# A change to a kernel

A Trainium2 kernel in raw Bass. Each change is traced through the code before it is run; then its result is given, and at the end why.

## The inputs

From the reference program:

~~~python
D_MODEL = 1024
BATCH = 1
SEQ = 512
DEPTH = 2
N_MEM = 256
BLOCK_Q = 128
MIX_WIDTH = D_MODEL
MEM_WIDTH = D_MODEL // 4
MAIN_WIDTH = MIX_WIDTH - MEM_WIDTH
MEM_HEADS = 4
MEM_DIM = MEM_WIDTH // MEM_HEADS
MLA_V = 64
MLA_HEADS = MAIN_WIDTH // MLA_V
MLA_NOPE = 64
MLA_ROPE = 32
MLA_QK = MLA_NOPE + MLA_ROPE
Q_LORA = 384
KV_LORA = 256
ROPE_THETA = 10000.0
MAX_POS_OFFSET = 4096
FOX_DIM = 64
FOX_HEADS = MAIN_WIDTH // FOX_DIM
EPS = 1e-6
N_A = (DEPTH + 1) // 2
N_B = DEPTH // 2
A_IN = Q_LORA + KV_LORA + MLA_ROPE + MEM_WIDTH + MIX_WIDTH
B_IN = 3 * MAIN_WIDTH + FOX_HEADS + MEM_WIDTH + MIX_WIDTH
CHUNK = 64
HGRN_BLOCK = 16
SB_BLOCK = 128
N_EVEN = (DEPTH + 1) // 2
N_ODD = DEPTH // 2
A_HEADS = 4
A_DK = 128
A_DV = 128
A_QK = A_HEADS * A_DK
A_V = A_HEADS * A_DV
B_HEADS = 4
B_HD = 128
B_WIDTH = B_HEADS * B_HD
P_EVEN = 2 * A_QK + 2 * A_V + 3 * B_WIDTH
MIX_EVEN = A_V + B_WIDTH
C_HEADS = 8
C_DQK = 64
C_DV = 128
C_QK = C_HEADS * C_DQK
C_V = C_HEADS * C_DV
def setup_inputs(seed=0):
    out = dict(first_inputs(seed))
    for name, value in second_inputs(seed + 1).items():
        if name != "x":
            out[name + "_2"] = value
    return out
def setup_inputs(seed=0):
    import zlib
    import numpy as np
    out = dict(_drawn_inputs(seed))
    spreads = {}
    factors = {'norm_pre': 2.839,
     'norm_post': 4.898,
     'mem_norm': 8.0,
     'q_norm_a': 6.825,
     'kv_norm_a': 4.431,
     'ada_b_2': 2.892,
     'norm_mix_g_2': 8.0,
     'norm_ffn_g_2': 8.0,
     'hgrn_norm_g_2': 8.0,
     'odd_conv_b_2': 64.0,
     'odd_norm_g_2': 64.0,
     'ffn_conv_b_2': 21.402,
     'final_g_2': 8.195,
     'odd_conv_w_2': 5.505}
    for name, (base, spread) in spreads.items():
        noise = np.random.default_rng([zlib.crc32(name.encode()), seed]).standard_normal(out[name].shape)
        drawn = base * np.exp(spread * noise) if base else spread * noise
        out[name] = jnp.asarray(drawn.astype(out[name].dtype))
    for name, factor in factors.items():
        out[name] = (out[name] * factor).astype(out[name].dtype)
    return out
~~~

## The kernel

This version passes the check below. Parts that the changes do not touch are left out, as marked.

~~~python
from contextlib import ExitStack
import numpy as np
import concourse.bass as bass
from concourse import mybir
P = 128
S = 512
NB = S // P
D = 1024
KT = D // P
M = 256
DEPTH = 2
EPS = 1e-6
HEADS = 12
MEM_HEADS = 4
Q_LORA, KV_LORA, ROPE, NOPE = 384, 256, 32, 64
MLA_SCALE = float(NOPE + ROPE) ** -0.5
HD = 64
MAIN = HEADS * HD
FFN = 2816
FT = FFN // P
FFN_PARTS = [(0, 12), (12, 22)]
HG_HEADS = 4
ML_HEADS = 8
RING = 3
SPLIT = 2
# ... lines 26 to 31 stand in the diff
AX_X = mybir.AxisListType.X
F32 = mybir.dt.float32
BF16 = mybir.dt.bfloat16
F32R = mybir.dt.float32r
I32 = mybir.dt.int32
U8 = mybir.dt.uint8
WIDE = [S - P * j for j in range(NB)]
OFF = [0, 512, 896, 1152]
PACK = sum(WIDE)
TRI_BANK = [(0, 0), (1, 0), (2, 0), (2, 256)]
VEC_ROWS = {}
for _tile, _names in enumerate([
        [("c_2", 8), ("norm_pre", 16), ("norm_post", 16), ("mem_norm", 8), ("q_norm_a", 3), ("kv_norm_a", 2),
         ("norm_mix_g_2", 16), ("norm_ffn_g_2", 16), ("hgrn_norm_g_2", 4), ("odd_norm_g_2", 8), ("final_g_2", 8),
         ("odd_conv_b_2", 8), ("hgrn_lb_2", 4)],
        [("ada_b_2", 96), ("odd_conv_w_2", 32)],
        [("ffn_conv_b_2", 44), ("ffn_conv_w_2/0", 66)],
        [("ffn_conv_w_2/1", 66)]]):
    _at = 0
    for _n, _k in _names:
        VEC_ROWS[_n] = (_tile, _at, _k)
        _at += _k
VEC_TILES = 4
SPLIT_AT, _at = {}, 0
for _n, _k in [("mem", 8), ("x_a", 8), ("cq", 3), ("ckv", 2), ("y_a", 8), ("x_b", 8), ("y_b", 8), ("x_even", 8),
               ("y_even", 8), ("x_ffn0", 8), ("ffn0/0", 12), ("ffn0/1", 10), ("x_odd", 8), ("y_odd", 8),
               ("x_ffn1", 8), ("ffn1/0", 12), ("ffn1/1", 10)]:
    SPLIT_AT[_n] = _at
    _at += _k
# ... lines 61 to 63 left out
def constants():
# ... lines 65 to 68 left out
    c[:, C_NINCL:C_NINCL + P] = -(i[None, :] <= i[:, None]).astype(np.float32)
    c[:, C_NONE:C_NONE + P] = -1.0
    c[:, C_CAUSAL:C_CAUSAL + P] = np.where(i[None, :] <= i[:, None], 0.0, -1e30)
    half = ROPE // 2
    for r in range(half):
        c[NOPE + r + half, C_ROT + r] = -1.0
        c[NOPE + r, C_ROT + r + half] = 1.0
    freq = np.float32(10000.0) ** (-np.arange(half, dtype=np.float32) / np.float32(half))
    c[NOPE:NOPE + ROPE, C_FREQ] = np.concatenate([freq, freq])
    m = np.zeros((P, len(HG_LEVELS) + 1, P), np.float32)
    s, t = i[:, None], i[None, :]
    m[:, 0] = s == t
    for n, h in enumerate(HG_LEVELS):
        m[:, n + 1] = (s // (2 * h) == t // (2 * h)) & (s // h % 2 == 0) & (t // h % 2 == 1)
    before = np.where(t <= s, -1e30, 0.0).astype(np.float32)
    return np.concatenate([c, m.reshape(P, -1), before], axis=1)
def weight_plan(a):
    def k8(name, w, lo, hi):
        v = w.rearrange("(t p) n -> p t n", p=P)
        return [(name, v[:, :, c:min(c + CHUNK, hi)], KT, min(CHUNK, hi - c)) for c in range(lo, hi, CHUNK)]
    plan = []
    ada = [("ada", c[1], KT, CHUNK) for l in range(DEPTH) for c in k8("ada", a["ada_w_2"][l], 0, 6 * D)]
    def add(chunks, per=0):
        for n, c in enumerate(chunks):
            plan.append(c)
            for _ in range((n + 1) * per // len(chunks) - n * per // len(chunks)):
                plan.append(ada.pop(0))
    for l in range(DEPTH):
        add(k8(f"mem{l}", a["w_mem_kv"][l], 0, 512))
# ... lines 98 to 104 stand in the diff
    add([("kv_up", kv[:, :, :, 0:NOPE], 2, MAIN), ("kv_up", kv[:, :, :, NOPE:NOPE + HD], 2, MAIN)])
    add(k8("out_a", a["w_out"][0], 0, D), 3)
# ... lines 107 to 113 stand in the diff
                          ("kb", 2560, 0), ("vb", 3072, 0)):
        add(k8("even." + name, w, lo, lo + 512), per)
    add(k8("even_out", a["even_w_out_2"][0], 0, D))
    def ffn(l):
        w = a["ffn_w_in_2"][l]
# ... lines 119 to 128 stand in the diff
    add(k8("odd.gates", w, 3008, 3088) + k8("odd.qk", w, 0, 1024) + k8("odd.v", w, 1024, 2048)
        + k8("odd.og", w, 2048, 3072))
    add(k8("odd_out", a["odd_w_out_2"][0], 0, D))
    ffn(1)
    return plan
class Engine:
    def __init__(self, eng):
        self.eng, self.seen = eng, {}
    def wait_ge(self, sem, value):
        if self.seen.get(sem.name, 0) < value:
            self.eng.wait_ge(sem, value)
            self.seen[sem.name] = value
class Chain:
    def __init__(self, eng, sem):
        self.eng, self.sem, self.n = eng, sem, 0
    def step(self, ins):
        ins.then_inc(self.sem, 1)
        self.n += 1
    def settle(self):
        self.eng.wait_ge(self.sem, self.n)
    def link(self, ins):
        self.step(ins)
        self.settle()
def two_block_kernel(nc, a, out):
    plan = weight_plan(a)
    landing = []
    for n, (_, src, kt, _) in enumerate(plan):
        landing.append((landing[n - RING] if n >= RING else 0) + 16 * (kt if len(src.shape) == 4 else 1))
    with ExitStack() as ctx:
# ... lines 158 to 164 left out
        ring = sb("ring", [P, RING, KT * CHUNK])
# ... lines 166 to 172 left out
        acc = sb("acc", [P, ACC, CHUNK])
# ... lines 174 to 184 left out
        wh = sb("wh", [P, SPLIT, KT * CHUNK], F32R)
        wl = sb("wl", [P, SPLIT, KT * CHUNK], F32R)
# ... lines 187 to 214 left out
        v1 = at("v1", 48, NB, MAIN)
        gate = at("gate", 60, KT, S)
# ... lines 217 to 274 left out
        ada_done, ada_summed = sem("ada_partial"), sem("ada_summed")
        cs_ready, mod_ready, const_ready = sem("silu_c_ready"), sem("mod_ready"), sem("bf16_constants")
# ... lines 277 to 282 left out
        dve_step, act_step = sem("dve_step"), sem("act_step")
# ... lines 284 to 313 left out
        def _(eng):
            pe = Engine(eng)
            owned = {"act": 0, "dve": 0, "scores": 0}
            counts = {"sq": 0, "sq_sum": 0, "ada": 0, "sum": 0, "hn": 0, "part": 0}
# ... lines 318 to 323 left out
            def side(key, owner, last):
                if last is None:
                    pe.wait_ge(ssq_taken, counts["hn"])
                else:
                    wait_emptied(pe, last)
                return opened(key, owner, ssq_bank)
            def opened(key, owner, b):
                index[key] = len(tiles)
                tiles.append((key, owner, owned[owner], b))
                tile_chunk.append(len(released) - 1)
                owned[owner] += 1
                return b
            def done(ins):
                ins.then_inc(filled, 1)
            def chunk(stage):
                n = len(chunks)
                name, _, kt, cols = plan[n]
                assert name == stage, (name, stage)
                chunks.append("pe")
                while len(chunks) < len(plan) and plan[len(chunks)][0] == "ada":
                    chunks.append("ada")
                    counts["ada"] += 1
                m = len(released)
                released.append(None)
                pe.wait_ge(wl_ready, m + 1)
                return m, [v[:, m % SPLIT, 0:kt * cols].rearrange("p (t n) -> p t n", t=kt) for v in (wh, wl)]
            def chunk_done(m, part=None):
                released[m] = (filled, len(tiles)) if part is None else (w_part, part)
            def ada_sums(lag):
# ... lines 353 to 358 stand in the diff
                    mm.then_inc(ada_summed, 1)
                    counts["sum"] += 1
            def three(o, ws, cols, xs, k, toks, first, last, swap=False):
                for i, (a_, b_) in enumerate(((0, 0), (0, 1), (1, 0))):
                    w, xx = ws[a_][:, k, cols], xs[b_][:, k, toks]
                    l_, r_ = (xx, w) if swap else (w, xx)
                    mm = eng.matmul(o, l_, r_, start=(first and i == 0), stop=(last and i == 2))
                return mm
            def features(key, owner, ws, cols, xs, kts, ready, n=S):
                b = bank(key, owner)
                for k in range(kts):
                    pe.wait_ge(xl_ready, SPLIT_AT[ready] + k + 1)
                    mm = three(b[0:cols.stop - cols.start, 0:n], ws, cols, xs, k, slice(0, n), k == 0, k == kts - 1)
                done(mm)
            def tokens(key, owner, ws, cols, xs, kts, blk, ready):
                b = bank(key, owner)
                pe.wait_ge(xl_ready, SPLIT_AT[ready] + kts)
                for k in range(kts):
                    mm = three(b[:, 0:cols.stop - cols.start], ws, cols, xs, k, slice(blk * P, (blk + 1) * P),
                               k == 0, k == kts - 1, swap=True)
                done(mm)
            def ssq(t, total):
                i = counts["sq"]
                pe.wait_ge(sq_ready, i + 1)
                if t == 0:
                    pe.wait_ge(ssq_taken, counts["hn"])
                    counts["hn"] += 1
                eng.matmul(ssq_bank[:, :], ones, sq[:, i % 2, :], start=(t == 0), stop=(t == total - 1)
                           ).then_inc(sq_used, 1)
                counts["sq"] += 1
            def ssq_summed():
                pe.wait_ge(ssq_taken, counts["hn"])
                counts["hn"] += 1
                counts["sq"] += KT - 2
                counts["sq_sum"] += 3
                pe.wait_ge(sq_added, counts["sq_sum"])
# ... lines 395 to 405 left out
            def project(stage, nchunks, owner, ready, xs, tok=False, lag=None):
                t = 0
                for _ in range(nchunks):
# ... lines 409 to 414 left out
                    elif cols == CHUNK:
# ... lines 416 to 420 left out
                    if lag is not None:
                        ada_sums(lag)
# ... lines 423 to 442 left out
            for k in range(4):
                i = counts["sq"]
# ... lines 445 to 448 left out
                counts["sq"] += 1
            counts["hn"] += 1
            for k in range(KT):
                ssq(k, KT)
            for l in range(DEPTH):
# ... lines 454 to 460 left out
                ada_sums(1)
            for c in range(2):
                m, ws = chunk("in_a.cq")
                wide([("cq", 2 * c + t) for t in range(2)], "act", ws, xa, KT, "x_a")
                chunk_done(m)
                ada_sums(1)
            m, ws = chunk("in_a.kr")
# ... lines 468 to 470 left out
            ada_sums(1)
            project("in_a.qm", 1, "act", "x_a", xa, lag=1)
# ... lines 473 to 479 left out
            project("in_a.gate", 4, "act", "x_a", xa, lag=1)
# ... lines 481 to 505 left out
            def attention(l):
                def scores(h):
                    if h == HEADS:
                        wait_emptied(pe, (("in_a.qm", "in_b.qm")[l], 1))
# ... lines 510 to 559 left out
            def out_first(l):
                stage, ready = ("out_a", "out_b")[l], ("y_a", "y_b")[l]
                for c in range(4):
# ... lines 563 to 565 left out
                    ada_sums(1)
# ... lines 567 to 570 left out
            m, ws = chunk("in_b.f")
            features(("f",), "act", ws, slice(0, P), xb, KT, "x_b")
            chunk_done(m)
            ada_sums(1)
            project("in_b.v", 3, "act", "x_b", xb, tok=True, lag=1)
            project("in_b.qm", 1, "act", "x_b", xb, lag=1)
            project("in_b.gate", 4, "act", "x_b", xb, lag=1)
            project("in_b.q", 3, "act", "x_b", xb, lag=1)
            project("in_b.k", 3, "act", "x_b", xb, lag=1)
            mark["att1"] = len(released)
            for s in range(3):
                wait_emptied(pe, ("in_b.v", s, NB - 1))
# ... lines 583 to 585 left out
            ada_sums(0)
# ... lines 587 to 630 left out
            for blk in range(NB):
                tokens(("even.vb", 0, blk), "act", ws, slice(0, CHUNK), xe, KT, blk, "x_even")
# ... lines 633 to 657 left out
            def stick_later_keys(h):
                pe.wait_ge(soft_masked, h + 1)
                sp = soft[h % 2]
                for j in range(NB):
# ... lines 662 to 667 left out
                    for i in range(j):
                        nb, c0 = TRI_BANK[i]
                        lo = c0 + (j - i) * P
                        mm = eng.matmul(zs[h % 2][nb][:, lo:lo + WIDE[j]], nones, src, start=False,
# ... lines 672 to 687 left out
            for blk in range(NB):
# ... lines 689 to 691 left out
                tokens(("even.vb", 1, blk), "act", ws, slice(0, CHUNK), xe, KT, blk, "x_even")
# ... lines 693 to 699 left out
            stick_scores(2)
            stick_later_keys(1)
            stick_scores(3)
            stick_apply(1)
            for h in (2, 3):
                stick_later_keys(h)
                stick_apply(h)
            def out_second(stage, parts, xs, ready, last=True):
                for c in range(4):
                    bs = [bank(stage + (2 * c + t,), "dve") for t in range(2)]
                    k0 = 0
                    for i in range(parts):
                        m, ws = chunk(stage[0])
                        tile_chunk[-1] = tile_chunk[-2] = m
                        kt = ws[0].shape[1]
                        for k in range(kt):
                            pe.wait_ge(xl_ready, SPLIT_AT[ready] + k0 + k + 1)
                            for t, b in enumerate(bs):
                                first, end = k0 + k == 0, (i == parts - 1 and k == kt - 1)
                                for j, (a_, b_) in enumerate(((0, 0), (0, 1), (1, 0))):
                                    mm = eng.matmul(b[:, :], ws[a_][:, k, t * P:(t + 1) * P], xs[b_][:, k0 + k, :],
                                                    start=(first and j == 0), stop=(end and j == 2))
                                if end:
                                    done(mm)
                        k0 += kt
                        if i < parts - 1:
                            mm.then_inc(w_part, 1)
                            counts["part"] += 1
# ... lines 728 to 733 stand in the diff
            def ffn(l):
                for part, (lo, hi) in enumerate(FFN_PARTS):
                    for t in range(lo, hi, 2):
                        for g, owner in (("a", "act"), ("g", "dve")):
                            m, ws = chunk(f"ffn{l}.{g}")
                            wide([("f" + g, l, t + i) for i in range(2)], owner, ws, xf, KT, f"x_ffn{l}")
                            chunk_done(m)
                            if l == 0:
                                ada_sums(1)
                    if l == 0 and part == 1:
                        ada_sums(0)
                    out_second((f"ffn{l}.out", part), 2, hsp, f"ffn{l}/{part}", last=(part == 1))
            ffn(0)
            m, ws = chunk("odd.gates")
            features(("og_rows",), "act", ws, slice(0, 80), xo, KT, "x_odd")
            chunk_done(m)
            project("odd.qk", 4, "act", "x_odd", xo)
            project("odd.v", 4, "act", "x_odd", xo, tok=True)
            project("odd.og", 4, "act", "x_odd", xo)
            mark["mlstm"] = len(released)
            pe.wait_ge(grows_ready, 1)
            b = bank(("gcol",), "dve")
            for j in range(NB):
                t = eng.transpose(b[:, j * ML_HEADS:(j + 1) * ML_HEADS], grow[4][0:8, j * P:(j + 1) * P],
                                  ident[0:8, 0:8])
            done(t)
            def ml_weights(h):
                pick = ident[0:8, h:h + 1].to_broadcast([8, P])
# ... lines 762 to 804 left out
            ffn(1)
            for half in range(2):
                for j in range(NB):
                    b = bank(("out", j, half), "dve")
                    pe.wait_ge(out_normed, KT // 2 * (half + 1))
                    for k in range(4):
                        t = eng.transpose(b[:, k * P:(k + 1) * P], out_n[:, 4 * half + k, j * P:(j + 1) * P], ident)
# ... lines 812 to 836 left out
        def _(eng):
# ... lines 838 to 842 left out
            for n, (name, src, kt, cols) in enumerate(plan):
                if n >= RING:
                    user = chunks[n - RING]
                    sp.wait_ge({"pe": wl_ready, "ada": ada_done}[user], chunks[:n - RING + 1].count(user))
# ... lines 847 to 853 left out
            for half in range(2):
                for j in range(NB):
                    wait_emptied(sp, ("out", j, half))
                    cols = slice(half * S, (half + 1) * S)
# ... lines 858 to 860 left out
        def _(eng):
            act = Engine(eng)
            chain = Chain(eng, act_step)
            used = {"sq": 0, "norm": 0, "w": 0, "n": 0, "added": 0, "summed": 0}
            sq_free = []
            pe_at = [n for n, c in enumerate(plan) if c[0] != "ada"]
# ... lines 867 to 870 left out
            def split_weights(upto):
                while used["w"] < min(upto, len(released)):
                    m = used["w"]
# ... lines 874 to 879 left out
                    used["w"] += 1
# ... lines 881 to 888 left out
            def high_normed(tmp, dst, ts=range(KT)):
                for t in ts:
                    used["n"] += 1
                    high(tmp[:, t % 2, :], dst[0][:, t, :], scaled, used["n"])
            def square(src, t=None):
                i = used["sq"]
# ... lines 895 to 897 left out
                used["sq"] += 1
                if t is not None and t < KT - 2:
                    used["added"] += (t % 2 == 0)
                    sq_free.append((sq_added, used["added"]))
                else:
                    used["summed"] += 1 + (t == KT - 2)
                    sq_free.append((sq_used, used["summed"]))
            def root(n=S):
                k = used["norm"]
                act.wait_ge(var_ready, k + 1)
                eng.activation(rstd[:, 0:n], var[:, 0:n], ACT.Sqrt).then_inc(rstd_ready, 1)
                used["norm"] += 1
# ... lines 910 to 940 left out
            for t in range(2):
                empty(("in_a.qm", t), qm[:, t, :])
# ... lines 943 to 954 left out
            for t in range(KT):
                empty(("in_a.gate", t), gate[:, t, :], ACT.Silu)
# ... lines 957 to 985 left out
            def out_first(l):
                stage = ("out_a", "out_b")[l]
                for t in range(KT):
                    wait_emptied(act, ("o", l, 2 * t + 1))
                    high(gate[:, t, :], ys[0][:, t, :])
# ... lines 991 to 1014 left out
            half_bank = (slice(0, P), slice(0, CHUNK))
            for s in range(3):
                for b in range(NB):
                    empty(("in_b.v", s, b), v1[:, b, CHUNK * s:CHUNK * (s + 1)], part=half_bank)
            for t in range(2):
                empty(("in_b.qm", t), qm[:, t, :])
            for t in range(KT):
                empty(("in_b.gate", t), gate[:, t, :], ACT.Silu)
# ... lines 1023 to 1028 left out
            for name, dst, scale in (("in_b.q", qf, HD ** -0.5), ("in_b.k", kf, 1.0)):
# ... lines 1030 to 1039 left out
            act.wait_ge(mod_ready, 2)
            def shift(l, part, tmp, dst):
                for t in range(KT):
                    used["n"] += 1
                    act.wait_ge(scaled, used["n"])
# ... lines 1045 to 1057 left out
            for s in range(2):
                for b in range(NB):
                    empty(("even.ia", s, b), va[:, b, CHUNK * s:CHUNK * (s + 1)], part=half_bank)
# ... lines 1061 to 1066 left out
            for b in range(NB):
                empty(("even.vb", 0, b), vb[:, b, 0:CHUNK], part=half_bank)
# ... lines 1069 to 1090 left out
            for b in range(NB):
                if b == NB - 1:
                    stick_weights(0)
                empty(("even.vb", 1, b), vb[:, b, CHUNK:2 * CHUNK], part=half_bank)
# ... lines 1095 to 1122 left out
            def ffn(l):
                for part, (lo, hi) in enumerate(FFN_PARTS):
                    for t0 in range(lo, hi + 1, 2):
# ... lines 1126 to 1131 left out
                        if t0 > lo:
                            for t in (t0 - 2, t0 - 1):
                                split_weights(tile_chunk[index[("fg", l, t)]] + 2)
                                wait_emptied(act, ("fg", l, t))
                                high(prod[:, t % 2, :], hsp[0][:, t - lo, :])
# ... lines 1137 to 1142 left out
                    if part == 0:
                        for t in range(KT):
                            split_weights(tile_chunk[index[(f"ffn{l}.out", part, t)]] + 2)
                out_second(f"ffn{l}.out", 1)
            ffn(0)
            act.wait_ge(mod_ready, 4)
# ... lines 1149 to 1156 left out
            for s in range(4):
                for b in range(NB):
                    empty(("odd.v", s, b), vo[:, b, CHUNK * s:CHUNK * (s + 1)], part=half_bank)
# ... lines 1160 to 1199 left out
            ffn(1)
        @block.vector
        def _(eng):
            dve = Engine(eng)
            chain = Chain(eng, dve_step)
            used = {"sq": 0, "norm": 0, "ada": 0, "x": 0, "squares": 0, "pairs": 0}
            ada_at = [n for n, c in enumerate(plan) if c[0] == "ada"]
            def ada_steps(count):
                for _ in range(count):
                    j = used["ada"]
                    n = ada_at[j]
                    w = ring[:, n % RING, :].rearrange("p (t n) -> p t n", t=KT)
                    dve.wait_ge(cs_ready, 1)
                    dve.wait_ge(landed[n % RING], landing[n])
                    if j >= ACC:
                        dve.wait_ge(ada_summed, j - ACC + 1)
                    s = acc[:, j % ACC, :]
                    chain.link(eng.tensor_scalar(s, w[:, 0, :], cs[:, 0:1], None, ALU.mult))
                    for k in range(1, KT):
                        ins = eng.scalar_tensor_tensor(out=s, in0=w[:, k, :], scalar=cs[:, k:k + 1], in1=s,
                                                       op0=ALU.mult, op1=ALU.add)
                        if k < KT - 1:
                            chain.link(ins)
                        else:
                            ins.then_inc(ada_done, 1)
                    used["ada"] += 1
            def add_squares(pair):
                i = used["squares"]
# ... lines 1228 to 1230 left out
                else:
                    dve.wait_ge(sq_added, used["pairs"])
# ... lines 1233 to 1235 left out
                used["pairs"] += 1
                used["squares"] += 2
            def inverse(count, width, n=S, squares=None):
                k = used["norm"]
                used["sq"] += count
                used["squares"] += count if squares is None else squares
                dve.wait_ge(sq_used, used["sq"])
# ... lines 1243 to 1247 left out
                used["norm"] += 1
            def normed(count, width, src, dst, gains, ready, n=S, squares=None):
                inverse(count, width, n, squares)
                dve.wait_ge(rstd_ready, used["norm"])
# ... lines 1252 to 1254 left out
            def low(src, dst, shift=None):
                used["x"] += 1
                dve.wait_ge(xh_ready, used["x"])
                hi, lo = dst
                hi = hi.bitcast(F32)
                if shift is None:
                    eng.tensor_tensor(lo, src, hi, ALU.subtract).then_inc(xl_ready, 1)
                else:
                    eng.scalar_tensor_tensor(out=lo, in0=src, scalar=shift, in1=hi, op0=ALU.add, op1=ALU.subtract
# ... lines 1264 to 1267 left out
            def normed_split(gains, tmp, dst, shifts=None, summed=False):
                if summed:
# ... lines 1270 to 1272 left out
                dve.wait_ge(rstd_ready, used["norm"])
                def tail(t):
                    low(tmp[:, t % 2, :], (dst[0][:, t, :], dst[1][:, t, :]), None if shifts is None else shifts[t])
                for t, g in enumerate(gains):
                    if t >= 2:
                        dve.wait_ge(xl_ready, used["x"])
# ... lines 1279 to 1304 left out
            chain.link(eng.tensor_scalar(tr, pr, float(1 / (2 * np.pi)), magic, ALU.mult, ALU.add))
            chain.link(eng.tensor_scalar(tr, tr, magic, None, ALU.subtract))
            rest = 2 * np.pi - 6.28125
            mid = float(np.float32(np.round(rest * 2 ** 20) / 2 ** 20))
            chain.link(eng.scalar_tensor_tensor(out=sr, in0=tr, scalar=-6.28125, in1=pr, op0=ALU.mult, op1=ALU.add))
            chain.link(eng.scalar_tensor_tensor(out=sr, in0=tr, scalar=-mid, in1=sr, op0=ALU.mult, op1=ALU.add))
            chain.link(eng.scalar_tensor_tensor(out=sr, in0=tr, scalar=-float(rest - mid), in1=sr, op0=ALU.mult,
                                                op1=ALU.add))
            lim = 3.1415925
            chain.link(eng.tensor_scalar(cr, sr, float(np.pi / 2), None, ALU.add))
            chain.link(eng.tensor_scalar(tr, cr, float(np.pi), 2 * float(np.pi), ALU.is_gt, ALU.mult))
            chain.link(eng.tensor_tensor(cr, cr, tr, ALU.subtract))
            eng.tensor_scalar(cr, cr, lim, -lim, ALU.min, ALU.max)
            eng.tensor_scalar(sr, sr, lim, -lim, ALU.min, ALU.max).then_inc(angle_ready, 1)
            dve.wait_ge(loaded_masks, 16)
            eng.tensor_copy(masks[:, :], masks_f[:, 0:(len(HG_LEVELS) + 1) * P]).then_inc(const_ready, 1)
            eng.tensor_copy(not_before[:, :], masks_f[:, (len(HG_LEVELS) + 1) * P:]).then_inc(const_ready, 1)
            eng.tensor_copy(identb[:, :], ident).then_inc(const_ready, 1)
            eng.tensor_copy(causal[:, :], consts[:, C_CAUSAL:C_CAUSAL + P]).then_inc(const_ready, 1)
            normed(3, Q_LORA, cq, cq, [vec("q_norm_a", t) for t in range(3)], cq_normed)
            lows(cq, cqs, 3)
            normed(2, KV_LORA, ckv, ckv, [vec("kv_norm_a", t) for t in range(2)], cq_normed)
            lows(ckv, ckvs, 2)
            def rotate(key, dst, par):
                b = take(dve, key, "dve")
                dve.wait_ge(sin_ready, 2)
                eng.tensor_tensor(rt[ropes, par, :], b[ropes, :], sr, ALU.mult).then_inc(emptied["dve"], 1)
                chain.link(eng.tensor_tensor(rt[ropes, 2 + par, :], dst, cr, ALU.mult))
                wait_emptied(dve, key)
# ... lines 1334 to 1340 stand in the diff
                if h >= 2:
                    dve.wait_ge(rope_done, h - 1)
                rotate(("qrot", h), qf[ropes, h, :], h % 2).then_inc(rope_done, 1)
            def attention(l):
                for h in range(16 + 2):
                    par = h % 2
                    if h < 16:
                        for i in range(NB):
                            n = (i + 1) * P if h < HEADS else M
                            scale = (MLA_SCALE, 1.0)[l] if h < HEADS else HD ** -0.5
                            b = peek(dve, ("s", l, h, i))
                            chain.link(eng.reduce_max(mx[:, par, i:i + 1], b[:, 0:n], AX_X))
                            eng.tensor_scalar(nmx[:, par, i:i + 1], mx[:, par, i:i + 1], -scale, None, ALU.mult
                                              ).then_inc(nmx_ready, 1)
                        wait_emptied(dve, ("s", l, h, NB - 1))
                        eng.reciprocal(rinv[:, par, :], rsum[:, par, :]).then_inc(rinv_ready, 1)
                        dve.wait_ge(rinv_ready, l * 16 + h + 1)
                        po, n = (6 * P, S) if h < HEADS else (3 * M, M)
                        w = probs[:, par, po:po + n]
                        eng.tensor_scalar(w, w, rinv[:, par, NB - 1:NB], None, ALU.mult).then_inc(last_ready, 1)
                    if 1 <= h <= 16:
                        transposed(eng, dve, l, h - 1, 1, "dve")
                    if h >= 2:
                        g = h - 2
                        b = take(dve, ("o", l, g), "dve")
                        rows = slice(HD * (g % 2), HD * (g % 2) + HD)
                        wait_emptied(dve, (("in_a.gate", "in_b.gate")[l], KT - 1))
                        ins = eng.tensor_tensor(gate[rows, g // 2, :], b[rows, :], gate[rows, g // 2, :], ALU.mult)
                        ins.then_inc(emptied["dve"], 1)
            attention(0)
            def out_first(l):
                lows(gate, ys, KT)
                for pair in range(3):
                    ada_steps(1)
                    add_squares(pair)
                inverse(3, D, squares=2)
                dve.wait_ge(rstd_ready, used["norm"])
                for t in range(KT):
                    eng.scalar_tensor_tensor(out=o1[:, t, :], in0=o1[:, t, :], scalar=vec("norm_post", KT * l + t),
                                             in1=rstd[:, :], op0=ALU.mult, op1=ALU.mult).then_inc(post_scaled, 1)
                for t in range(POOL_ADDS, KT):
                    dve.wait_ge(post_scaled, l * KT + t + 1)
                    eng.tensor_tensor(x[:, t, :], x[:, t, :], o1[:, t, :], ALU.add).then_inc(x_added, 1)
            out_first(0)
            normed_split([vec("norm_pre", KT + t) for t in range(KT)], tmp_b, xb)
            def log_sigmoid(z, t, lf, s_log):
                dve.wait_ge(s_log, 1)
                chain.link(eng.scalar_tensor_tensor(out=lf, in0=z, scalar=0.0, in1=t, op0=ALU.min, op1=ALU.subtract))
            wait_emptied(dve, ("f",))
            fr = [frow[0:HEADS, n, :] for n in range(6)]
            log_sigmoid(fr[0], fr[1], fr[2], f_log)
# ... lines 1392 to 1403 stand in the diff
                    tile, row, _ = VEC_ROWS[name]
                    g = vecs[:, tile * P + row + 8 * l:tile * P + row + 8 * l + 8]
                    c = 48 * l + 8 * part
                    eng.scalar_tensor_tensor(out=gmod[:, 2 * l + n, :], in0=mod[:, c:c + 8], scalar=1.0, in1=g,
                                             op0=ALU.add, op1=ALU.mult).then_inc(mod_ready, 1)
                dve.wait_ge(mod_ready, 2 * (l + 1))
            modulation(0)
            def modulated(j, l, part, tmp, dst):
                c = 48 * l + 8 * part
                normed_split([gmod[:, j, t:t + 1] for t in range(KT)], tmp, dst,
                             [mod[:, c + t:c + t + 1] for t in range(KT)], summed=(j > 0))
            modulated(0, 0, 0, tmp_e, xe)
            tile, row, _ = VEC_ROWS["hgrn_lb_2"]
            lb_in = vecs[:, tile * P + row:tile * P + row + 4]
            eng.tensor_tensor(lbt[:, 0, :], lb_in, lb_in, ALU.subtract).then_inc(lb_diff, 1)
            dve.wait_ge(lb_exp, 1)
            chain.link(eng.reciprocal(lbt[:, 2, :], lbt[:, 1, :]))
            chain.link(eng.tensor_tensor(lbt[:, 2, :], lbt[:, 1, :], lbt[:, 2, :], ALU.mult))
            chain.link(eng.tensor_tensor(lbt[:, 2, :], lbt[:, 2, :], lbt[:, 2, :], ALU.subtract))
            eng.tensor_scalar(lbt[:, 3, :], lbt[:, 2, :], -1.0, 1.0, ALU.mult, ALU.add).then_inc(lb_ready, 1)
            ada_steps(6)
            def masked(key, n, last=None):
                for h in range(HG_HEADS):
                    if last is not None:
                        wait_emptied(dve, last + (h,))
                    b = take(dve, key + (h,), "dve")
                    mk = masks[:, n * P:(n + 1) * P].unsqueeze(1).to_broadcast([P, NB, P])
                    eng.copy_predicated(at_d[:, h, :].rearrange("p (b t) -> p b t", b=NB), mk,
                                        b[:, :].rearrange("p (b t) -> p b t", b=NB)).then_inc(emptied["dve"], 1)
            def halves(v, half):
                u = v[:].rearrange("p h (n two m) -> p (h n) two m", two=2, m=half)
                return u[:, :, 0, :], u[:, :, 1, :]
            def level(n):
                half = 1 << n
                X = hx[n % 2]
                xl, xr = halves(X, half)
                kl, _ = halves(hk, half)
                _, qr = halves(hq, half)
                pbl, _ = halves(pb, half)
                _, pfr = halves(pf, half)
# ... lines 1444 to 1447 left out
            def double(n):
                half = 1 << n
                u = pf[:].rearrange("p h (n two m) -> p (h n) two m", two=2, m=half)
                v = pb[:].rearrange("p h (n two m) -> p (h n) two m", two=2, m=half)
                shape = [P, HG_HEADS * S // (2 * half), half]
                chain.settle()
                dve.wait_ge(hx_ready, n + 1)
                chain.link(eng.tensor_tensor(v[:, :, 0, :], v[:, :, 0, :], u[:, :, 1, half - 1:half].to_broadcast(shape),
                                             ALU.mult))
                chain.link(eng.tensor_tensor(u[:, :, 1, :], u[:, :, 1, :], u[:, :, 0, half - 1:half].to_broadcast(shape),
# ... lines 1458 to 1482 left out
                    dve.wait_ge(rstd_heads, h + 1)
                    chain.link(eng.scalar_tensor_tensor(out=hk[:, h, :], in0=hk[:, h, :],
                                                        scalar=vec("hgrn_norm_g_2", h), in1=hx[0][:, h, :],
                                                        op0=ALU.mult, op1=ALU.mult))
                    eng.tensor_tensor(y2[:, h, :], y2[:, h, :], hk[:, h, :], ALU.mult).then_inc(y_heads, 1)
            def softplus(h):
                dve.wait_ge(soft_log, h + 1)
                if h >= 2:
                    dve.wait_ge(stick_sums, h - 1)
                for j in range(3):
                    b = peek(dve, ("z", h, j))
                    n = S if j == 0 else 384
                    c = slice(OFF[j], OFF[j] + n)
                    ins = eng.scalar_tensor_tensor(out=soft[h % 2][:, c], in0=b[:, 0:n], scalar=0.0, in1=lnb[:, c],
                                                   op0=ALU.max, op1=ALU.add)
                ins.then_inc(soft_ready, 1)
            softplus(0)
            for h in range(HG_HEADS):
                head_inverse("hs", h, hx[0][:, h, :])
            softplus(1)
            softplus(2)
            head_norms()
            softplus(3)
            def out_second(stage, l, part, summed=True):
                for t in range(KT):
                    b = take(dve, stage + (t,), "dve")
                    col = 48 * l + 8 * part + t
                    eng.scalar_tensor_tensor(out=x[:, t, :], in0=b[:, :], scalar=mod[:, col:col + 1],
# ... lines 1511 to 1516 stand in the diff
            def ffn(l):
                name = f"ffn_conv_w_2/{l}"
                dve.wait_ge(pads, l + 1)
                def convolve(t):
                    i = l * FT + t
                    wait_emptied(dve, ("fa", l, t))
                    if i >= 2:
                        dve.wait_ge(gelu_ready, i - 1)
                    r, u = a_raw[t % 2], conv[t % 2][:]
                    chain.link(eng.tensor_scalar(u, r[:, 0:S], vec(name, t), vec("ffn_conv_b_2", FT * l + t),
                                                 ALU.mult, ALU.add))
                    chain.link(eng.scalar_tensor_tensor(out=u, in0=r[:, 1:1 + S], scalar=vec(name, FT + t),
                                                        in1=u, op0=ALU.mult, op1=ALU.add))
                    eng.scalar_tensor_tensor(out=u, in0=r[:, 2:2 + S], scalar=vec(name, 2 * FT + t), in1=u,
                                             op0=ALU.mult, op1=ALU.add).then_inc(conv_ready, 1)
                for part, (lo, hi) in enumerate(FFN_PARTS):
                    for t0 in range(lo, hi + 1, 2):
                        if t0 < hi:
# ... lines 1535 to 1541 stand in the diff
                        if t0 < hi:
                            for t in (t0, t0 + 1):
                                b = take(dve, ("fg", l, t), "dve")
                                dve.wait_ge(gelu_ready, l * FT + t + 1)
                                dve.wait_ge(xl_ready, used["x"])
                                eng.tensor_tensor(prod[:, t % 2, :], b[:, :], gel[t % 2][:], ALU.mult
                                                  ).then_inc(emptied["dve"], 1)
                    if l == 0 and part == 1:
                        modulation(1)
                    out_second((f"ffn{l}.out", part), l, 5, part == 1)
            ffn(0)
            modulated(2, 1, 0, tmp_o, xo)
            gr = [g[0:8, :] for g in grow]
            dve.wait_ge(gates_moved, 16)
            log_sigmoid(gr[1], gr[2], gr[3], g_log)
            chain.link(eng.memset(gr[2], 1.0))
            chain.link(eng.tensor_tensor_scan(gr[6], gr[2], gr[3], 0.0, ALU.mult, ALU.add))
            eng.tensor_tensor(gr[4], gr[0], gr[6], ALU.subtract).then_inc(grows_ready, 1)
            dve.wait_ge(grows_ready, 1)
            chain.link(eng.tensor_tensor_scan(gr[5], gr[2], gr[4], 0.0, ALU.mult, ALU.max))
            eng.tensor_tensor(gr[6], gr[6], gr[5], ALU.add).then_inc(m_ready, 1)
            def wcol(k, t):
                return vec("odd_conv_w_2", KT * k + t)
            dve.wait_ge(qk_pads, 1)
            for t in range(KT):
                wait_emptied(dve, ("odd.qk", t))
                u = qkc[:, t, :]
                chain.link(eng.tensor_scalar(u, qk_raw[:, t, 0:S], wcol(0, t), vec("odd_conv_b_2", t),
                                             ALU.mult, ALU.add))
# ... lines 1571 to 1619 left out
            ffn(1)
            normed(3, D, x, out_n, [vec("final_g_2", t) for t in range(KT)], out_normed, squares=2)
            for half in range(2):
                for j in range(NB):
                    empty(("out", j, half), out_tok[:, j, half * S:(half + 1) * S])
        @block.gpsimd
        def _(eng):
            pool = Engine(eng)
            low_done = [0]
            pe_at = [n for n, c in enumerate(plan) if c[0] != "ada"]
# ... lines 1630 to 1639 left out
            low_weights(tile_chunk[index[("in_a.gate", KT - 1)]] + 2)
            peek(pool, ("in_a.gate", KT - 1))
# ... lines 1642 to 1662 left out
            low_weights(tile_chunk[index[("in_b.v", 0, 0)]] + 2)
# ... lines 1664 to 1730 left out
~~~

## The check

Each version is built for the chip and then run in the instruction-level simulator with its race detector on. The run must end, and the outputs must be finite and agree with the reference within bounds. A version can fail by a data race, a semaphore race, a deadlock, NaN or inf, wrong values, a read of memory that it has not written, or a refusal by the build. The simulator fills memory that was never written with NaN and refuses most reads of bytes that still belong to an earlier tile.

## Change 1, to the kernel above

~~~diff
--- before.py
+++ after.py
@@ -26,6 +26,7 @@
 CHUNK = 256
 ROT = 6
 POOL_ADDS = 5
+ADA_FIRST = 26
 ACC = 2
 ALU = mybir.AluOpType
 ACT = mybir.ActivationFunctionType
@@ -98,7 +99,7 @@
     w = a["w_in_a"][0]
     add(k8("in_a.cq", w, 0, 256) + k8("in_a.cq", w, 256, 512) + k8("in_a.kr", w, 512, 672)
         + k8("in_a.qm", w, 672, 928))
-    add(k8("in_a.gate", w, 928, 1952), 5)
+    add(k8("in_a.gate", w, 928, 1952), 6)
     q = a["w_q_up_a"][0].rearrange("(t p) n -> p t n", p=P)
     add([("q_up", q[:, :, n * 576:(n + 1) * 576], 3, 576) for n in range(2)])
     kv = a["w_kv_up_a"][0].rearrange("(t p) (h n) -> p t h n", p=P, n=NOPE + HD)
@@ -107,7 +108,7 @@
     w = a["w_in_b"][0]
     add(k8("in_b.f", w, 3 * MAIN, 3 * MAIN + P) + k8("in_b.v", w, 2 * MAIN, 3 * MAIN)
         + k8("in_b.qm", w, 2316, 2572) + k8("in_b.gate", w, 2572, 3596) + k8("in_b.q", w, 0, MAIN)
-        + k8("in_b.k", w, MAIN, 2 * MAIN), 13)
+        + k8("in_b.k", w, MAIN, 2 * MAIN), 15)
     add(k8("out_b", a["w_out"][1], 0, D), 3)
     w = a["even_w_in_2"][0]
     for name, lo, per in (("qa", 0, 2), ("fa", 512, 2), ("ia", 1024, 2), ("ga", 1536, 0), ("qb", 2048, 0),
@@ -119,10 +120,11 @@
         v = a["ffn_w_out_2"][l].rearrange("(t p) n -> p t n", p=P)
         for lo, hi in FFN_PARTS:
             for x, g in zip(k8(f"ffn{l}.a", w, lo * P, hi * P), k8(f"ffn{l}.g", w, FFN + lo * P, FFN + hi * P)):
-                add([x, g], min(len(ada), 2))
+                add([x, g], min(len(ada), 1))
             half = (hi - lo) // 2
             for c in range(0, D, CHUNK):
-                add([(f"ffn{l}.out", v[:, t:t + half, c:c + CHUNK], half, CHUNK) for t in (lo, lo + half)])
+                add([(f"ffn{l}.out", v[:, t:t + half, c:c + CHUNK], half, CHUNK) for t in (lo, lo + half)],
+                    int(l == 0 and lo == 0))
     ffn(0)
     assert not ada
     w = a["odd_w_in_2"][0]
@@ -353,6 +355,8 @@
                 while counts["sum"] < counts["ada"] - lag:
                     j = counts["sum"]
                     pe.wait_ge(ada_done, j + 1)
+                    if j >= ADA_FIRST:
+                        pe.wait_ge(mod_ready, 2)
                     for half in range(2):
                         mm = eng.matmul(mod_bank[:, 2 * j + half:2 * j + half + 1],
                                         acc[:, j % ACC, half * P:(half + 1) * P], ones[:, 0:1], start=True, stop=True)
@@ -728,6 +732,8 @@
                             chunk_done(m, counts["part"])
                         else:
                             chunk_done(m)
+                    if counts["sum"] < 48:
+                        ada_sums(1)
                 if last:
                     ssq_summed()
             out_second(("even_out",), 1, ye, "y_even")
@@ -1334,7 +1340,7 @@
                 return eng.tensor_tensor(dst, rt[ropes, par, :], rt[ropes, 2 + par, :], ALU.add)
             dve.wait_ge(xl_ready, used["x"])
             rotate(("krot",), kr[ropes, :], 1).then_inc(kr_ready, 1)
-            ada_steps(5)
+            ada_steps(6)
             for h in range(HEADS):
                 if h == 1:
                     dve.wait_ge(kr_ready, 1)
@@ -1392,12 +1398,12 @@
             chain.link(eng.memset(fr[5], 1.0))
             chain.link(eng.tensor_tensor_scan(fr[3], fr[5], fr[2], 0.0, ALU.mult, ALU.add))
             eng.tensor_scalar(fr[4], fr[3], -1.0, None, ALU.mult).then_inc(frows_ready, 1)
-            ada_steps(13)
+            ada_steps(15)
             attention(1)
             out_first(1)
             def modulation(l):
                 half = slice(48 * l, 48 * l + 48)
-                dve.wait_ge(ada_summed, 24 * (l + 1))
+                dve.wait_ge(ada_summed, (ADA_FIRST, 48)[l])
                 chain.link(eng.tensor_tensor(mod[:, half], mod_bank[:, half], vecs[:, P + 48 * l:P + 48 * l + 48],
                                              ALU.add))
                 for n, (part, name) in enumerate([(1, "norm_mix_g_2"), (4, "norm_ffn_g_2")]):
@@ -1511,6 +1517,8 @@
                                              in1=x[:, t, :], op0=ALU.mult, op1=ALU.add).then_inc(emptied["dve"], 1)
                     if summed and t % 2 and t < KT - 2:
                         add_squares(t // 2)
+                    if l == 0 and t % 2 and not summed:
+                        ada_steps(1)
             lows(y2, ye, KT)
             out_second(("even_out",), 0, 2)
             modulated(1, 0, 3, tmp_f, xf)
@@ -1535,7 +1543,7 @@
                             convolve(t0)
                             convolve(t0 + 1)
                             if l == 0:
-                                ada_steps(min(2, 48 - used["ada"]))
+                                ada_steps(1)
                         if t0 > lo:
                             for t in (t0 - 2, t0 - 1):
                                 low(prod[:, t % 2, :], (hsp[0][:, t - lo, :], hsp[1][:, t - lo, :]))
~~~

### Trace

1. Hunks in order.
 - New constant `ADA_FIRST = 26`.
 - Plan: "ada" chunks after `in_a.gate` 5 to 6, and in the in_b block 13 to 15.
 - Plan, ffn: one "ada" per a/g pair instead of up to two, plus one per column chunk of `ffn0.out` part 0.
 - PE `ada_sums`: wait `mod_ready` >= 2 for j >= 26, before the `mod_bank` matmul.
 - PE `out_second`: `ada_sums(1)` per c while sum < 48.
 - DVE: `ada_steps` 5 to 6 and 13 to 15; modulation waits 26 and 48; one step per odd t in the unsummed `out_second`; one step per ffn pair.

2. Plan totals. The list holds 2 x 24 = 48 chunks. New: 6 + 3 + 15 + 3 = 27, then even 2+2+2 = 33, ffn0 part 0 pairs 6 = 39, out part 0 4 x 1 = 43, part 1 pairs 5 = 48. `assert not ada` holds. For l = 1, `min(len(ada), 1)` is 0 and `int(l == 0 and lo == 0)` is 0, so nothing pops an empty list.

3. DVE totals. 6, out_first 3, 15, out_first 3 = 27; `ada_steps(6)` = 33; part 0 pairs = 39; `out_second` part 0 at t = 1, 3, 5, 7 = 43; part 1 pairs = 48. `even_out` has `summed=True` and l = 1 calls fail `l == 0`, so neither adds a step. Counts and order match the plan.

4. Can modulation(0) ever see 26? PE in `out_first(1)`: 3 over 4 chunks gives 0, 1, 1, 1. Ada counts after c = 0..3 are 24, 25, 26, 27, and `ada_sums(1)` sums to 23, 24, 25, 26. Sum 26 means j = 25, below 26, so no `mod_ready` wait is met. It needs `ada_done` 26, which DVE gives in the second `ada_steps(1)` of `out_first`, after pair 0 only. DVE j = 26 waits `ada_summed` 25, reached at c = 3 at the latest before PE needs anything from it. The wait for 26 is met.

5. Does the new PE wait form a cycle? It first applies at j = 26. The old version needed 24 sums before modulation(0) while its `out_first` lag left 23, so the printed `ada_sums(0)`, or a later call, stands after `out_first(1)`. Its exact neighbours are left out. With it there, PE blocks at j = 26 until `mod_ready` 2. DVE needs `ada_summed` 26 (already given) and its own `out_first(1)` to finish, whose `inverse` needs the sums of squares. The printed `out_second` puts `ssq_summed()` at its own end; for `out_first` that line is left out. No printed line puts it behind `ada_sums(0)`. If the printed `ada_sums(0)` instead ran before `attention(1)`, the count there is 24, and j = 26 would not be reached. No cycle shows.

6. Is `mod_bank` read while PE writes it? The Trainium skill's PSUM page says a TensorE write with a VectorE read on one bank and quadrant collides even at disjoint columns. modulation(0) reads columns 0:48, which j = 0..23 wrote. j = 24 and 25 write columns 48..51, covered by the wait for 26. j = 26 waits for `mod_ready` 2, incremented by the two gmod ops, issued after `chain.link` settled the only read of `mod_bank`. Between both waits no matmul can touch the bank. modulation(1) waits 48, after which no sum is left. Each sum is two `start=True, stop=True` matmuls, so cleared written-bits cost nothing, as no group stays open.

7. The `acc` slots: DVE j waits `ada_summed` j - 1 before rewriting slot j % 2, and PE j waits `ada_done` j + 1. DVE j = 27 needs 26. j = 28 needs 27, hence `mod_ready` 2; `ada_steps(6)` comes after `modulation(0)` in the DVE stream. No circular wait.

8. Ring order in in_a.gate: 6 over 4 gives 1, 2, 1, 2: g0 a0 g1 a1 a2 g2 a3 g3 a4 a5. a2 is three after a0, so it waits for DVE's first step, and g2 queues behind it. In the old order g2 itself was three after a0, the same dependence. PE at g1 counts 3 and sums to 2: a1 waits only for g0's slot. At g3 it counts 6 and sums 5: a4 waits for g2's slot and DVE j = 4 for sum 3. a5 waits for a3. All met.

9. Ring order in in_b: 1 + 3 + 1 + 4 + 3 + 3 = 15 chunks, one ada each: f a9 v0 a10 v1. v1 now waits for a9, which DVE takes only after `f_log`. Old order f v0 a v1 a v2 made v2 wait so. Does ACT need v1 before `f_log`? The empty helper is left out; printed calls split to `tile_chunk + 2`, so emptying f needs v0 at most. Emptying `("in_b.v", 1, b)` needed v2 in the old version, so `f_log` precedes the unbroken s loop, which is the first place to need v1. v0 waits for a8, done in `out_first(0)`. Pool's `low_weights` up to v1 simply waits for it. PE after f: count 10, sum to 9, `ada_done` 9 already given. The suspicion closes.

10. ffn0 part 0. Pair p: a, g, ada. PE at g sums 33 + p, needing `ada_done` 33 + p, given by pair p - 1 (33 stands before pair 0). Last pair: count 39, sum 38. DVE j = 38 waits sum 37. Each slot's previous user is the same kind of chunk, so a, g and ada only follow their own kind and the queue head.

11. `out_second` part 0: o, o', ada per c. c = 0: count 40, sum 39, `ada_done` 39 from pair 5. DVE takes t = 0, 1, then j = 39 waits sum 38. c = 1: count 41, sum 40, `ada_done` 40 from t = 1. c = 3: count 43, sum 42, `ada_done` 42 from t = 5. DVE at t = 7, j = 42, waits sum 41, given at c = 2. The A40 load waits for A39, which needs only c = 0's tiles. `tile_chunk` indexes PE chunks alone, so splitting is not shifted. For `even_out` the count is 33, sum 32, with 33 done by DVE.

12. Part 1: five pairs end with count 48; `ada_sums(0)` gives 48 before `out_second`, whose guard then skips. DVE does its 48th step at t0 = 20, ahead of `modulation(1)`. Fewer steps between `convolve` and `low` leave their own waits (`gelu_ready`, `xh_ready`) intact; the old version already ran the last pairs with none.

13. Weighing. Plan, DVE and PE counts agree at 27, 33, 39, 43 and 48, and operands are of unchanged kinds. The riskiest access is the `mod_bank` write of j = 26 beside the read in `modulation(0)`; `pe.wait_ge(mod_ready, 2)` closes it. The residual risk is the unseen placement of `ssq_summed()` in `out_first`. The forecast is that the check is passed.

Verdict before the run: it passes the check (chance of passing: 88 in 100).

### Result

The version passed the check.

## Why change 1 passed

A near version failed with a data race:

~~~text
PsumBankConflict: PSUM bank conflict (core 0): PE WRITE(bank7) and the earlier DVE READ(bank7) both use PSUM bank 7, partitions 0-31, and nothing orders them: the earlier instruction is DVE instruction #828 and engine PE is only synchronized with DVE instructions through #827.
Prior Instruction I-14216 : DVE TensorTensor out=[dt.float32@mod_set:[[96, 128], [1, 48]]] in=[dt.float32@bank7_set:[[512, 128], [1, 48]], dt.float32@vecs_set+128:[[512, 128], [1, 48]]] op=AluOpType.add  update:S[dve_step]++1
[cut]
~~~

From that version to this one:

~~~diff
--- before.py
+++ after.py
@@ -27,4 +27,5 @@
 ROT = 6
 POOL_ADDS = 5
+ADA_FIRST = 26
 ACC = 2
 ALU = mybir.AluOpType
@@ -355,4 +356,6 @@
                     j = counts["sum"]
                     pe.wait_ge(ada_done, j + 1)
+                    if j >= ADA_FIRST:
+                        pe.wait_ge(mod_ready, 2)
                     for half in range(2):
                         mm = eng.matmul(mod_bank[:, 2 * j + half:2 * j + half + 1],
@@ -1401,5 +1404,5 @@
             def modulation(l):
                 half = slice(48 * l, 48 * l + 48)
-                dve.wait_ge(ada_summed, 24 * (l + 1))
+                dve.wait_ge(ada_summed, (ADA_FIRST, 48)[l])
                 chain.link(eng.tensor_tensor(mod[:, half], mod_bank[:, half], vecs[:, P + 48 * l:P + 48 * l + 48],
                                              ALU.add))
~~~

The place most easily broken is the PSUM bank of `mod_bank`. `modulation(0)` reads its columns 0 to 47 on DVE, and later `ada` sums write other columns of the same bank from PE.

By the time `out_first(1)` ends on DVE, 27 partial sums exist, so j = 24, 25 and 26 are all past the 24 that the read needs. Two lines bracket the read. `dve.wait_ge(ada_summed, (ADA_FIRST, 48)[l])` holds it until 26 sums have completed, which covers j = 24 and 25. `pe.wait_ge(mod_ready, 2)` holds j = 26 until both gmod operations have completed, and these follow the `chain.link` that settles the read. PE reaches 26 sums without that wait, so no cycle forms in the printed lines.

The near version waited for 24 only and had no `mod_ready` wait in `ada_sums` on PE. Its message names the DVE add from `bank7` into `mod`, #828, and a PE write to bank 7, with PE synchronized only through #827. The PE write is likely one of j = 24 to 26; the message does not name it. `ada_done` cannot order it, since those increments precede the read.

The rule is in the message and in the Trainium skill's PSUM page: two engines on one bank and quadrant need an order, even at disjoint columns.

The trace in hindsight. The forecast was right. The forecast was right for the read's bank: step 6 decided it: it placed j = 24 and 25 before the read and j = 26 after it, and the last is what the near version lacked.

Step 10 is false in "a, g and ada only follow their own kind". For the first pair of `ffn(0)`, the ring's three previous users are the last three `even_out` chunks. These are PE chunks, so the conclusion stands.

Step 5 rested on left-out lines for the placement of `ada_sums(0)` and of `ssq_summed()` in `out_first`, and step 9 on the left-out `empty` helper. The pass settles in the simulator that none of these deadlocks. Behaviour on the chip was not run.

To carry over. When a change lets TensorE sums run past the count that a VectorE read of the same PSUM bank waits for, check both sides: that the read waits for every earlier write, and that the next write waits for the read, even at disjoint columns.
